# A change to a kernel

A Trainium2 kernel in raw Bass. Each change is traced through the code before it is run; then its result is given, and at the end why.

## The inputs

From the reference program:

~~~python
D_MODEL = 1024
BATCH = 1
SEQ = 256
DEPTH = 1
EPS = 1e-6
D_FF = 2816
MLA_HEADS = 8
MLA_Q_RANK = 384
MLA_KV_RANK = 256
MLA_NOPE = 64
MLA_ROPE = 32
MLA_V = 64
MLA_THETA = 10000.0
MLA_WIDTH = MLA_HEADS * MLA_V
DIL_HEADS = 8
DIL_HEAD_DIM = 64
DIL_PATTERNS = ((128, 1), (512, 4), (2048, 16))
DIL_WIDTH = DIL_HEADS * DIL_HEAD_DIM
ROPE_THETA = 500000.0
ROPE_DIM = DIL_HEAD_DIM // 4
N_BRANCH = 2
Q_BLOCK = 128
NEG = -1e30
IN_SPLITS = (MLA_Q_RANK, MLA_KV_RANK, MLA_ROPE, DIL_WIDTH, DIL_WIDTH, DIL_WIDTH, N_BRANCH * D_MODEL)
IN_DIM = int(sum(IN_SPLITS))
GRID_W = 64
CTX_LEN = 256
CONV_W = 3
M_HEADS = 4
M_HEAD_DIM = 128
M_WIDTH = M_HEADS * M_HEAD_DIM
M_CHUNK = 64
A_HEADS = 4
A_SUB_DIM = 64
A_V_DIM = 2 * A_SUB_DIM
A_WIDTH = A_HEADS * A_V_DIM
ROPE_BASE = 10000.0
ROPE_FREQS = A_SUB_DIM // 4
S_HEADS = 8
S_HEAD_DIM = 64
S_WIDTH = S_HEADS * S_HEAD_DIM
S_GROUPS = 2
S_STATE = 128
S_CHUNK = 64
S_CONV_DIM = S_WIDTH + 2 * S_GROUPS * S_STATE
N_BRANCH_2 = 3
def setup_inputs(seed=0):
    out = dict(first_inputs(seed))
    for name, value in second_inputs(seed + 1).items():
        if name != "x":
            out[name + "_2"] = value
    return out
def setup_inputs(seed=0):
    import zlib
    import numpy as np
    out = dict(_drawn_inputs(seed))
    spreads = {}
    factors = {'ffn2_post_g': 3.69,
     'b_mod_2': 3.35,
     'norm1_g_2': 6.407,
     'norm2_g_2': 5.452,
     'm_conv_w_2': 3.408,
     'm_conv_b_2': 200.0,
     'm_igate_b_2': 200.0,
     'm_fgate_b_2': 2.906,
     'm_norm_g_2': 21.651,
     'a_qnorm_g_2': 8.0,
     'a_knorm_g_2': 8.0,
     'a_lambda_2': 8.0,
     'a_subln_g_2': 22.159,
     's_conv_b_2': 25.104,
     's_d_2': 200.0,
     's_norm_g_2': 8.0}
    for name, (base, spread) in spreads.items():
        noise = np.random.default_rng([zlib.crc32(name.encode()), seed]).standard_normal(out[name].shape)
        drawn = base * np.exp(spread * noise) if base else spread * noise
        out[name] = __import__('jax').numpy.asarray(drawn.astype(out[name].dtype))
    for name, factor in factors.items():
        out[name] = (out[name] * factor).astype(out[name].dtype)
    return out
~~~

## The kernel

This version passes the check below. Parts that the changes do not touch are left out, as marked.

~~~python
from contextlib import ExitStack
import numpy as np
import concourse.bass as bass
from concourse import mybir
F32 = mybir.dt.float32
F32R = mybir.dt.float32r
I32 = mybir.dt.int32
ALU = mybir.AluOpType
ACT = mybir.ActivationFunctionType
AX_X = mybir.AxisListType.X
P = 128
T = 256
TT = 2 * T
# ... lines 14 to 16 left out
FC = FF // P
TILE = 1024
RING = 6
EPS = 1e-6
NEG = -1e30
HEADS = 8
Q_RANK, KV_RANK, NOPE, ROPE_D = 384, 256, 64, 32
SCALE_MLA = float(NOPE + ROPE_D) ** -0.5
# ... lines 25 to 72 left out
AT = {(m, n): t for t, (m, _, n) in enumerate(ORDER)}
# ... lines 74 to 78 left out
    return at, n
VEC, NVEC = columns([
    ("ffn1_pre", 8), ("ffn1_post", 8), ("mix_pre", 8), ("mix_post", 8), ("ffn2_pre", 8), ("ffn2_post", 8),
    ("bgate", 16), ("q_norm", 3), ("kv_norm", 2), ("norm1", 8), ("norm2", 8), ("bmod", 48),
    ("mconv", 24), ("mconv_b", 8), ("mnorm", 4), ("aqn", 1), ("akn", 1), ("subln", 1),
    ("sconv", 24), ("sconv_b", 8), ("sskip", 4), ("snorm", 4), ("fconv", 3 * 2 * FC),
# ... lines 85 to 91 stand in the diff
def table_constants():
    c = np.zeros((P, NCST), np.float32)
    put = lambda name, a: c.__setitem__((slice(0, a.shape[0]), slice(CST[name], CST[name] + a.shape[1])), a)
    put("ident", np.eye(P, dtype=np.float32))
    r = np.zeros((P, ROPE_D), np.float32)
    half = ROPE_D // 2
    for m in range(half):
        r[64 + m + half, m] = -1.0
        r[64 + m, m + half] = 1.0
    put("rot_mla", r)
    r = np.zeros((P, P), np.float32)
# ... lines 103 to 106 left out
    put("rot_dil", r)
    r = np.zeros((P, P), np.float32)
# ... lines 109 to 116 left out
    place = np.stack([t // grid_w, t % grid_w]).astype(np.float32)
    p = np.arange(P)
    ang = place[(p % 64) // 32][:, :] * inv[p % 16][:, None]
    put("cos_att", np.cos(ang).astype(np.float32))
    put("sin_att", np.sin(ang).astype(np.float32))
    f = np.zeros((P, 2), np.float32)
# ... lines 123 to 127 left out
    put("freq", f)
# ... lines 129 to 131 left out
    bias = np.where(count > 0, np.log(np.maximum(count, 1.0)), NEG).astype(np.float32)
    put("dil_bias", bias.reshape(2, P, T).transpose(1, 0, 2).reshape(P, 2 * T))
    s = np.ones((P, 1), np.float32)
    s[0:64] = -1.0
    put("sign", s)
    m = np.ones((P, T), np.float32)
# ... lines 138 to 149 stand in the diff
    return c
def regions(names, start=0):
    at, n = {}, start
    for name, width in names:
        at[name] = (n, width)
        n += width
    return at, n
MEM, END_COMMON = regions([
    ("ring", RING * TILE), ("h", DC * T), ("u", DC * TT), ("vec", NVEC), ("cst", NCST),
    ("hidden", 2 * T), ("silu", 2 * T), ("root", T), ("inv", T), ("ones", P), ("small", 448), ("modc", 96),
    ("scratch", 4096), ("gates", 24 * T)])
SPLIT_AT = MEM["gates"][0]
# ... lines 162 to 165 left out
ARENA_2, END_2 = regions([
# ... lines 167 to 169 left out
ATT, _ = regions([("aq", 1024), ("ak", 2048), ("av", 2048), ("after_av", 16), ("mo", 1024), ("ya", 1024)],
# ... lines 171 to 207 left out
NORM_AT = {name: i for i, name in enumerate(NORMS)}
# ... lines 209 to 211 left out
SQ_BASE = {name: sum(SQUARES.get(m, 4) for m in NORMS[:i]) for i, name in enumerate(NORMS)}
SCALED = ["ffn1_pre", "mix_pre", "ffn2_pre", "norm2"]
POSTS = ["ffn1_post", "mix_post", "ffn2_post"]
FFNS = ["1", "2", "3"]
BANKED = ([f"cq{n}" for n in range(3)] + [f"ckv{n}" for n in range(2)]
          + [f"dq{n}" for n in range(4)] + ["kr"] + [f"dk{n}" for n in range(4)]
          + ["rdq0", "rdq1", "rdk0", "rdk1"] + [f"uk{n}" for n in range(4)] + [f"uq{n}" for n in range(4)]
          + [f"ruq{n}" for n in range(4)] + ["rkr"] + [f"g1_{n}" for n in range(16)]
          + [f"m1_{n}" for n in range(8)]
# ... lines 221 to 229 stand in the diff
    "ish", "krow", "rq", "kb0", "kb1", "kb2", "kb3", "raq0", "raq1", "rak0", "rak1"]
SMALL.sort(key=lambda n: BANK_AT[n])
SMALL_AT = {name: i for i, name in enumerate(SMALL)}
CONV = ([("mk", n, 4 + n) for n in range(4)] + [("mq", n, n) for n in range(4)]
        + [("sx", n, n) for n in range(4)] + [("sb", n, 4 + n) for n in range(2)]
        + [("sc", n, 6 + n) for n in range(2)])
def tile_of(name):
    for m in ("g1_", "g2_"):
# ... lines 238 to 246 left out
def two_blocks(nc, dram):
    with ExitStack() as ctx:
        start = -(-nc.sbuf_base // 32) * 32
        low = ctx.enter_context(nc.sbuf_tensor("low", [P, SPLIT_AT], F32))
        high = ctx.enter_context(nc.sbuf_tensor("high", [P, END_ALL - SPLIT_AT], F32))
        parts = nc.alloc_sbuf_tensor_at("parts", [P, END_PARTS], F32R, offset=start + 4 * SPLIT_AT)
        psum = ctx.enter_context(nc.psum_tensor("psum", [P, 8, 512], F32))
        sems = {}
        def S(name):
            if name not in sems:
                sems[name] = ctx.enter_context(nc.semaphore(name))
            return sems[name]
        def place(at, width):
            if at < SPLIT_AT:
                return low[:, at:at + width]
            return high[:, at - SPLIT_AT:at - SPLIT_AT + width]
# ... lines 263 to 274 left out
        u2 = view(MEM, "u", DC)
        vec = view(MEM, "vec")
        cst = view(MEM, "cst")
# ... lines 278 to 280 left out
        silu = view(MEM, "silu", 2)
# ... lines 282 to 287 left out
        branch_uppers = nc.alloc_sbuf_tensor_at("branch_uppers", [P, 6 * TILE], F32R, offset=start + 4 * (ARENA_2["xdt"][0] - 6 * TILE))
        branch_parts = nc.alloc_sbuf_tensor_at("branch_parts", [P, 6 * 4 * T], F32R,
                                               offset=start + 4 * ARENA_2["xdt"][0])
        bp = branch_parts[:, :].rearrange("p (b x c t) -> p b x c t", b=3, x=2, c=4)
# ... lines 292 to 322 left out
        rq = small[:, 120:136]
# ... lines 324 to 327 left out
        eps = small[:, 440:441]
        row_exp = small[:, 441:442]
        ident = cst[:, CST["ident"]:CST["ident"] + P]
        def c(name, width, a=0, b=P):
            return cst[a:b, CST[name]:CST[name] + width]
        def v(name, i=0, a=0, b=P):
            return vec[a:b, VEC[name] + i:VEC[name] + i + 1]
# ... lines 335 to 354 left out
        mst, ym = A2("mst", 6), A2("ym", 4)
        sx, sB, sC, sz, ys = A2("sx", 4), A2("sB", 2), A2("sC", 2), A2("sz", 4), A2("ys", 4)
        x_tokens = place(ARENA_2["xdt"][0], 2048).rearrange("p (s f) -> p s f", s=4)
        both_ways = [place(at, 1024).rearrange("p (s t) -> p s t", s=4)
                     for at in (ARENA_2["xdt"][0] + 2048, ARENA_2["xdt"][0] + 3072,
                                ARENA_2["mk"][0], ARENA_2["mk"][0] + 1024)]
        sg = place(ARENA_2["sg"][0], 2048).rearrange("p (g s t) -> p g s t", g=2, s=4)
# ... lines 362 to 364 left out
        aq, ak, av, ya = (view(ATT, n, 4) for n in ("aq", "ak", "av", "ya"))
        raw, z, sp, da, bsum, mrow, r0 = (view(ROWS, n) for n in ("raw", "z", "sp", "da", "b", "m", "r0"))
        colr = view(ROWS, "colr", 4)
        sc0 = MEM["scratch"][0]
        arg = low[:, sc0:sc0 + 2048].rearrange("p (x s t) -> p x s t", x=2, s=4)
        wgt = low[:, sc0 + 2048:sc0 + 4096].rearrange("p (x s t) -> p x s t", x=2, s=4)
        prob2 = low[:, sc0:sc0 + 2048].rearrange("p (x b k) -> p x b k", x=2, b=2)
# ... lines 372 to 380 stand in the diff
        cg, ca = (place(ARENA_2["sz"][0] + n * TT, TT).rearrange("p (a b) -> p a b", a=2)
                  for n in range(2))
        def bank_free(eng, name):
            i = BANK_AT[name]
            if i >= 2:
                eng.wait_ge(S(f"bank{i % 2}_read"), i // 2)
        def product_ready(eng, name):
            if name in SMALL_AT:
                eng.wait_ge(S("small_products"), SMALL_AT[name] + 1)
            else:
                eng.wait_ge(S("tiles_used"), tile_of(name) + 1)
        def evacuated(eng, *names):
            for name in names:
                i = BANK_AT[name]
                eng.wait_ge(S(f"bank{i % 2}_read"), i // 2 + 1)
        def bank(name):
            return psum[:, PJ[BANK_AT[name] % 2], :]
        def read_done(name):
            return S(f"bank{BANK_AT[name] % 2}_read")
# ... lines 400 to 413 left out
        def _(sp_):
# ... lines 415 to 420 left out
            with sp_.Fori(1, NT // RING) as i:
                for s in range(RING):
                    sp_.wait_ge(S("tiles_used"), (i - 1) * RING + s + 1)
                    sp_.dma_start(ring[:, s, :], dram["stream"][bass.ds(i * RING + s, 1)].rearrange("a p n -> (a p) n"))\
                       .then_inc(S(f"slot{s}_loaded"), 16)
            for t in range(NT // RING * RING, NT):
                sp_.wait_ge(S("tiles_used"), t - RING + 1)
# ... lines 428 to 433 left out
        def _(pe):
            def tile_wait(t, more=0):
                pe.wait_ge(S(f"slot{t % RING}_loaded"), more * 16 + 16 * (t // RING + 1))
                return ring[:, t % RING, :]
            def cols(t, out, rhs, more=0, chunk_ready=lambda k: None):
                w = tile_wait(t, more)
# ... lines 440 to 442 left out
                mm.then_inc(S("tiles_used"), 1)
# ... lines 444 to 446 left out
            def split_cols(t, out, hi, lo, chunk_ready=lambda k: None):
# ... lines 448 to 451 left out
                mm.then_inc(S("tiles_used"), 1)
# ... lines 453 to 465 left out
            def split_wide(name, toks, hi, lo, banks):
                for kk in range(4):
# ... lines 468 to 475 left out
                    mm.then_inc(S("tiles_used"), 1)
# ... lines 477 to 505 left out
            def ffn(k):
                base = FC * k
                def gate_up(par, t, more=0, hid=None):
                    if hid is not None:
                        pe.wait_ge(S("hidden_ready"), hid)
                    for a in range(2):
# ... lines 512 to 523 left out
                        mm.then_inc(S("tiles_used"), 1)
# ... lines 525 to 532 left out
                                mm.then_inc(S("tiles_used"), 1)
# ... lines 534 to 542 left out
                    mm.then_inc(S("tiles_used"), 1)
# ... lines 544 to 577 left out
            def wide(name, toks, lhs, banks):
                for kk in range(4):
                    w = tile_wait(AT[(name, kk)])
                    for n in range(toks):
                        for j in range(2):
                            mm = pe.matmul(psum[:, banks[n], :], lhs(2 * kk + j, n), w[:, j * 512:(j + 1) * 512],
                                           start=kk + j == 0, stop=kk + j == 4)
                    mm.then_inc(S("tiles_used"), 1)
# ... lines 586 to 596 left out
            def project(name, out=None, rhs=u1k, **kw):
                bank_free(pe, name)
                cols(tile_of(name), bank(name)[:, 0:T] if out is None else out, rhs, **kw)
# ... lines 600 to 643 left out
                mm.then_inc(S("tiles_used" if n == 3 else "small_products"), 1)
# ... lines 645 to 649 left out
            mm.then_inc(S("tiles_used"), 1)
# ... lines 651 to 732 left out
                        mm.then_inc(S("tiles_used"), 1)
# ... lines 734 to 759 left out
                    mm.then_inc(S("tiles_used"), 1)
# ... lines 761 to 775 left out
            both = lambda k: u2[:, k, :]
            lat = lambda k: u2[:, k, T:TT]
# ... lines 778 to 786 left out
            pe.matmul(bank("ish")[0:64, :], ident[:, 16:80], raw[:, :], start=True, stop=True)\
              .then_inc(S("small_products"), 1)
# ... lines 789 to 836 left out
            def m_rows(hd):
                if hd:
                    pe.wait_ge(S("m_args"), 2 * hd)
                for d in range(2):
                    own = slice(32 * d, 32 * d + 32)
# ... lines 842 to 866 left out
            def s_rows(hd):
# ... lines 868 to 871 left out
                else:
                    pe.wait_ge(S("s_args"), 2 * (hd - 1))
                for d in range(2):
                    own = slice(64 + 32 * d, 96 + 32 * d)
# ... lines 876 to 879 left out
            def s_sum_pair(n):
                if n:
                    pe.wait_ge(S("s_out"), 2 * n)
# ... lines 883 to 905 left out
            for n in range(4):
                project(f"g2_{8 + 2 * n}", None, lat)
                s_rows(2 * n + 1)
                project(f"g2_{9 + 2 * n}", None, lat)
# ... lines 910 to 912 left out
            def memory_turn():
                pe.wait_ge(S("s_args"), 16)
# ... lines 915 to 918 left out
                                          m_heads[:, k, hd, :], ident)
                mm.then_inc(S("m_turned"), 1)
            def space_sums():
                pe.wait_ge(S("branch_squares"), 1)
                for f in range(4):
# ... lines 924 to 975 stand in the diff
                    mm = pe.matmul(psum[:, (0 if i % 2 == 0 else 6) + b, :], aq[64 * b:64 * b + 64, hd, j * P:(j + 1) * P],
                                   ak[64 * b:64 * b + 64, hd, :], start=True, stop=True)
                mm.then_inc(S("a_scores"), 1)
            def a_turn(i):
                pe.wait_ge(S("a_probs"), i + 1)
# ... lines 981 to 985 left out
            def a_values(i):
# ... lines 987 to 989 left out
                for s in range(4):
                    mm = pe.matmul(psum[:, 3, 0:P], av[:, s, i // 2 * P:(i // 2 + 1) * P], probt2[:, i % 2, s, :],
# ... lines 992 to 999 left out
            def spread_head(hd):
                pe.wait_ge(S("head_inverses"), 2 if hd == 3 else 1)
                out = head_spread(hd)
                for j in range(2):
                    mm = pe.matmul(out[:, j * P:(j + 1) * P],
                                   head_inverses[:, 2 * hd + j:2 * hd + j + 1].broadcast_to([P, P]), ident,
# ... lines 1006 to 1011 stand in the diff
                if i < 7:
                    project(f"g2_{17 + i}", None, lat)
                a_turn(i)
                if i:
                    a_values(i - 1)
# ... lines 1017 to 1020 left out
            def branch(m, pair, a):
# ... lines 1022 to 1026 left out
                for k in range(4):
                    pe.wait_ge(S("branch_parts"), (1, 3 + k, 2)[s])
                    mm = split_product(branch_bank(pair, m, a), w, slice((4 * a + k) * P, (4 * a + k + 1) * P),
                                       (bp[:, s, 0, k], bp[:, s, 1, k]), k == 0, k == 3)
                if a:
                    mm.then_inc(S("tiles_used"), 1)
# ... lines 1033 to 1046 left out
            pe.wait_ge(S("branches"), 9)
# ... lines 1048 to 1053 left out
            def out_chunks(n, first, last, start):
# ... lines 1055 to 1059 left out
                if last == DC:
                    mm.then_inc(S("tiles_used"), 1)
# ... lines 1062 to 1076 left out
        def _(act):
# ... lines 1078 to 1082 left out
            def square_pair(k, src, scale=1.0, to=sq):
                act.activation(to[:, 2 * k:2 * k + 2, :], src, ACT.Square, scale=scale).then_inc(S("squares"), 1)
            def square_chunk(n, src, scale=1.0, to=sq):
                act.activation(to[:, n, :], src, ACT.Square, scale=scale).then_inc(S("squares"), 1)
            def take_root(name, features):
                i = NORM_AT[name]
                act.wait_ge(S("sums"), i + 1)
                act.activation(roots[:, 2 * i:2 * i + 2], psum[:, SUMS, 2 * i:2 * i + 2], ACT.Sqrt,
                               scale=1.0 / features, bias=eps).then_inc(S("roots"), 2)
            def take_root_deferred(name):
# ... lines 1093 to 1095 left out
                if pre != "mix_pre":
                    act.wait_ge(S("sums"), i + 1)
                    act.activation(roots[:, 2 * i:2 * i + 2], psum[:, SUMS, 2 * i:2 * i + 2], ACT.Sqrt,
                                   scale=1.0 / features).then_inc(S("roots"), 2)
# ... lines 1100 to 1102 left out
                for j in range(2):
                    act.activation(roots[:, 2 * i + j:2 * i + j + 1], psum[:, SUMS, 2 * i + j:2 * i + j + 1], ACT.Sqrt,
                                   scale=1.0 / features, bias=eps_rows[:, e + j:e + j + 1]).then_inc(S("roots"), 1)
            def copy_inverse(name, dst):
                act.wait_ge(S("spread"), NORM_AT[name] + 1)
                act.activation(dst, half_bank(SUMS, 1), ACT.Copy).then_inc(S("inv_copied"), 1)
            def input_upper(k, n, g):
                act.activation(u_hi[:, n, :], h[:, n, :], ACT.Identity, scale=v(g, n)).then_inc(S("input_upper"), 1)
# ... lines 1111 to 1113 left out
            def upper(k, j, more=0):
                t = AT[(f"gate{FFNS[k]}", 0)] + j
                act.wait_ge(S(f"slot{t % RING}_loaded"), more * 16 + 16 * (t // RING + 1))
                if k or j >= RING or not isinstance(more, int):
                    act.wait_ge(S("tiles_used"), more * RING + (t - RING + 1))
# ... lines 1119 to 1147 left out
            def ffn(k, beside=lambda i: None, tail=lambda par: None):
                base = FC * k
                def gate(par, f, reuse, more=None):
                    act.wait_ge(S("gates_scaled"), f + (base + 1))
                    act.activation(silu[:, par, :], silu[:, par, :], ACT.Silu).then_inc(S("silus"), 1)
                feed_forward(k, gate, beside, tail)
            def ffn_conv():
                base = 2 * FC
                def gate(par, f, reuse, more):
                    used = AT[("up3", f)] + 1 if isinstance(f, int) else more * RING + (AT[("up3", 2 + par)] + 1)
                    act.wait_ge(S("tiles_used"), used)
                    act.wait_ge(S("hidden_ready"), f + (base - 1))
                    for s, dst in enumerate((cg, ca)):
                        act.activation(dst[:, par, :], half_bank(PJ[par], s), ACT.Identity,
                                       scale=vec[:, bass.ds(f + (VEC["fconv"] + FC * (2 + s)), 1)])\
# ... lines 1163 to 1170 left out
                act.wait_ge(S("tiles_used"), max([t - RING] + last[-1:]) + 1)
# ... lines 1172 to 1179 left out
            def copy_bank(name, dst, src=None, func=ACT.Copy, **kw):
                product_ready(act, name)
                act.activation(dst, bank(name)[:, 0:T] if src is None else src, func, **kw).then_inc(read_done(name), 1)
# ... lines 1183 to 1221 left out
                        act.wait_ge(S("tiles_used"), AT[(f"down{FFNS[k]}", FC - 1)] + 1)
# ... lines 1223 to 1273 left out
            act.wait_ge(S("tiles_used"), AT[("dv", 3)] + 1)
            for n in range(2):
                act.activation(vd[:, n, :], psum[:, n, :], ACT.Identity,
                               scale=inverses[:, 2 * NORM_AT["mix_pre"] + n:2 * NORM_AT["mix_pre"] + n + 1])\
# ... lines 1278 to 1283 left out
            act.wait_ge(S("tiles_used"), AT[("uv", 0)] + 1)
# ... lines 1285 to 1291 left out
            def exps(k):
# ... lines 1293 to 1296 left out
                for j in range(2):
                    src = sbias[:, k % 2, j, :] if k < 8 else psum[:, k % 2, j * T:(j + 1) * T]
                    act.activation(prob[:, k % 2, j, :], src, ACT.Exp, bias=negmax[:, x + j:x + j + 1],
                                   scale=1.0 if k < 8 else SCALE_MLA, accum_out=den[:, x + j:x + j + 1])\
# ... lines 1301 to 1310 left out
            for k in range(16):
                evacuated(act, f"g1_{k}")
                act.activation(gates[:, k, :], rt[:, k % 2 * T:(k % 2 + 1) * T], ACT.Tanh, scale=0.5,
                               bias=bhalf[:, k:k + 1]).then_inc(S("g1_done"), 1)
# ... lines 1315 to 1328 left out
                    act.wait_ge(S("tiles_used"), AT[("out1", n - 2)] + 1)
# ... lines 1330 to 1335 left out
            act.wait_ge(S("tiles_used"), AT[("out1", 6)] + 1)
            square_chunk(6, out_acc[6], 0.5)
            uppers(1, 3, 4)
            act.wait_ge(S("tiles_used"), AT[("out1", 7)] + 1)
# ... lines 1340 to 1351 left out
            def shift_ctx(i):
                act.wait_ge(S("prescaled"), i + 1)
                act.activation(p2_hi_ctx[:, bass.ds(i, 1), :], u2[:, bass.ds(i, 1), 0:T], ACT.Identity,
                               bias=modc[:, bass.ds(i, 1), 1:2]).then_inc(S("input_uppers"), 1)
# ... lines 1356 to 1380 left out
            def conv(i, between=None):
# ... lines 1382 to 1388 left out
                act.activation(dst, src, ACT.Identity, scale=v(table, 8 + wt)).then_inc(S("conv_center2"), 1)
                evacuated(act, name)
                act.activation(dst, dst, ACT.Silu, bias=v(table + "_b", wt)).then_inc(S("conv_done"), 1)
# ... lines 1392 to 1397 left out
            act.activation(sp, sp, ACT.Ln, bias=1.0).then_inc(S("rows_log"), 1)
# ... lines 1399 to 1402 left out
            act.wait_ge(S("tiles_used"), AT[("mv", 3)] + 1)
# ... lines 1404 to 1413 left out
            act.activation(t0, psum[:, 0, :], ACT.Copy).then_inc(S("cols_copied"), 1)
            act.wait_ge(S("cols_turned"), 3)
            act.activation(m_floor, psum[:, 3, 0:P], ACT.Copy).then_inc(S("cols_copied"), 1)
            for n in range(4):
                copy_bank(f"sz{n}", sz[:, n, :], None, ACT.Silu)
                act.wait_ge(S("x_turned"), n + 1)
                act.activation(x_tokens[:, n, :], psum[:, 3 if n % 2 else 0, :], ACT.Copy).then_inc(S("x_copied"), 1)
            def m_scores(hd):
# ... lines 1422 to 1424 left out
                act.activation(mst[:, 0:4, :], psum[:, 2:4, :], ACT.Copy, scale=SCALE_M).then_inc(S("m_scores_part"), 1)
                act.activation(mst[:, 4:6, :], psum[:, 2, :], ACT.Copy, scale=SCALE_M).then_inc(S("m_scores_copied"), 1)
# ... lines 1427 to 1440 left out
            for i in range(8):
# ... lines 1442 to 1446 left out
                if i >= 6:
                    act.wait_ge(S("sg_ready"), i - 5)
                    act.activation(sg[:, i - 6], psum[:, 2:4, :], ACT.Copy).then_inc(S("sg_copied"), 1)
# ... lines 1450 to 1459 left out
            def s_out(hd):
                r = slice(64 * (hd % 2), 64 * (hd % 2) + 64)
                act.wait_ge(S("s_sums"), hd // 2 * 2 + 2)
                act.activation(ys[r, hd // 2, :], psum[r, 6 + hd % 2, 0:T], ACT.Copy).then_inc(S("s_out"), 1)
            s_exps(0)
            for hd in range(8):
                copy_bank(f"g2_{8 + hd}", gates[:, 8 + hd, :], None, ACT.Tanh, scale=0.5)
# ... lines 1467 to 1469 left out
                    m_squares(3)
                elif hd % 2 == 0:
                    s_out(hd - 2)
                    s_out(hd - 1)
            s_out(6)
# ... lines 1475 to 1506 stand in the diff
                if i >= 2:
                    act.wait_ge(S("a_turned"), i - 1)
                x = 2 * (i % 2)
                for b in range(2):
                    act.activation(prob2[:, i % 2, b, :], psum[:, (0 if i % 2 == 0 else 6) + b, :], ACT.Exp,
                                   bias=negmax[:, x + b:x + b + 1], scale=rq[:, 2 * i + b:2 * i + b + 1],
                                   accum_out=den[:, x + b:x + b + 1]).then_inc(S("a_exps"), 1)
            def head_squares(hd):
                act.wait_ge(S("a_out"), 2 * hd + 2)
                act.activation(sq_heads[:, hd, :], ya[:, hd, :], ACT.Square).then_inc(S("branch_squares"), 1)
            a_exps(0)
            for i in range(8):
                if i < 7:
                    copy_bank(f"g2_{17 + i}", gates[:, 17 + i, :], None, ACT.Tanh, scale=0.5)
# ... lines 1521 to 1527 left out
                act.activation(probt2[:, i % 2], psum[:, 2, :], ACT.Copy).then_inc(S("a_turned_copied"), 1)
# ... lines 1529 to 1533 left out
            def head_root(first, last, count):
                act.wait_ge(S("head_sums"), count)
                act.activation(head_roots[:, 2 * first:2 * last], psum[:, 1 if first == 3 else 0, 2 * first:2 * last],
                               ACT.Sqrt, scale=1.0 / 128, bias=eps).then_inc(S("head_roots"), 1)
            def head_upper(hd):
                act.wait_ge(S("branches"), 6 + hd)
                act.activation(bp[:, 1, 0, hd], ya[:, hd, :], ACT.Copy).then_inc(S("branch_uppers"), 1)
# ... lines 1541 to 1579 left out
        def _(dve):
# ... lines 1581 to 1623 left out
            def lower(k, j, more=0):
                t = AT[(f"gate{FFNS[k]}", 0)] + j
                dve.wait_ge(S("upper_ready"), more * RING + (3 * FC * k + j + 1))
                dve.tensor_tensor(ring_lo[:, j % RING, :], ring[:, t % RING, :], ring_hi[:, j % RING, :],
                                  ALU.subtract).then_inc(S("lower_ready"), 1)
            def lower_hidden(par, count):
                dve.wait_ge(S("hidden_upper"), count + 1)
                dve.tensor_tensor(hidden_lo[:, par, :], hidden[:, par, :], hidden_hi[:, par, :],
                                  ALU.subtract).then_inc(S("hidden_split"), 1)
            def lower_input(k, n, g):
                dve.wait_ge(S("input_upper"), DC * k + n + 1)
                dve.scalar_tensor_tensor(out=u_lo[:, n, :], in0=h[:, n, :], scalar=v(g, n), in1=u_hi[:, n, :],
                                         op0=ALU.mult, op1=ALU.subtract).then_inc(S("input_split"), 1)
# ... lines 1637 to 1677 left out
                    dve.wait_ge(S("tiles_used"), gate_done + 1)
# ... lines 1679 to 1758 left out
                    link(dve.tensor_scalar(ang[:, n, s, :], posf, c("freq", 2)[:, n:n + 1], None, ALU.mult))
# ... lines 1760 to 1773 left out
            def rotate(x, rows, name, sin, cos, t, heads, done):
                product_ready(dve, name)
                width = heads * T
                rot = bank(name)[rows, 0:width].rearrange("p (a b) -> p a b", a=heads)
                wide_ = lambda a: a.unsqueeze(1).broadcast_to([rows.stop - rows.start, heads, T])
                tt = t[rows, 0:width].rearrange("p (a b) -> p a b", a=heads)
                dve.tensor_tensor(tt, rot, wide_(sin), ALU.mult).then_inc(read_done(name), 1)
                link(dve.tensor_tensor(x, x, wide_(cos), ALU.mult))
                evacuated(dve, name)
                dve.tensor_tensor(x, x, tt, ALU.add).then_inc(S(done), 1)
            product_ready(dve, "kr")
            dve.tensor_tensor(kr[64:96, :], bank("kr")[64:96, 0:T], inv_mix[64:96, :], ALU.mult).then_inc(read_done("kr"), 1)
            all_rows, mla_rows = slice(0, P), slice(64, 96)
# ... lines 1787 to 1926 left out
            dve.tensor_scalar(z, raw, c("sign", 1), row_bias, ALU.mult, ALU.add).then_inc(S("rows_z"), 1)
# ... lines 1928 to 1954 left out
            dve.scalar_tensor_tensor(out=r0[0:64, :], in0=bank("ish")[0:64, :], scalar=v("row_ibias", 0, 0, 64),
                                     in1=bsum[0:64, :], op0=ALU.add, op1=ALU.subtract).then_inc(read_done("ish"), 1)
# ... lines 1957 to 1963 left out
            link(dve.tensor_tensor_scan(rowl[64:96, :], c("reset", T, 64, 96), da[64:96, T:TT], 0.0, ALU.mult, ALU.add))
            link(dve.tensor_tensor_scan(rowl[96:P, ::-1], c("reset", T, 96, P)[:, ::-1], da[96:P, 0:T][:, ::-1], 0.0,
                                        ALU.mult, ALU.add))
# ... lines 1967 to 1988 left out
            dve.wait_ge(S("tiles_used"), AT[("sz", 3)] + 1)
# ... lines 1990 to 2035 left out
            def s_args(hd):
                dve.wait_ge(S("s_rows"), hd + 1)
                dve.wait_ge(S("cols_shifted"), 2)
                for d in range(2):
# ... lines 2040 to 2045 left out
                    dve.tensor_tensor(arg[:, d].rearrange("p s (j t) -> p s j t", j=4),
                                      row.unsqueeze(1).broadcast_to([P, 4, 4, CHUNK]),
                                      col.broadcast_to([P, 4, 4, CHUNK]), ALU.add).then_inc(S("s_args"), 1)
# ... lines 2049 to 2070 left out
            for hd in range(8):
                if hd < 7:
                    s_args(hd + 1)
                s_weights(hd)
            dve.wait_ge(S("s_out"), 8)
            for f in range(4):
                link(dve.scalar_tensor_tensor(out=ys[:, f, :], in0=sx[:, f, T:TT], scalar=v("sskip", f), in1=ys[:, f, :],
                                              op0=ALU.mult, op1=ALU.add))
            dve.tensor_tensor(ys, ys, sz, ALU.mult).then_inc(S("ys_done"), 1)
# ... lines 2080 to 2083 left out
               .then_inc(S("m_scaled"), 1)
            dve.wait_ge(S("m_turned"), 1)
            dve.tensor_tensor(ym.rearrange("p (b h) t -> p b (h t)", b=2), psum[:, 2:4, :],
                              mo.rearrange("p (b h) t -> p b (h t)", b=2), ALU.mult).then_inc(S("branches"), 1)
            dve.wait_ge(S("branch_roots"), 1)
            link(dve.reciprocal(hidden, hidden))
# ... lines 2090 to 2118 stand in the diff
                dve.wait_ge(S("a_scores"), i + 1)
                if i >= 2:
                    dve.wait_ge(S("a_exps"), 2 * (i - 1))
                link(dve.tensor_reduce(dmax[:, x:x + 2], psum[:, b:b + 2, :], AX_X, ALU.max))
                dve.scalar_tensor_tensor(out=negmax[:, x:x + 2], in0=dmax[:, x:x + 2], scalar=-1.0,
                                         in1=rq[:, 2 * i:2 * i + 2], op0=ALU.mult, op1=ALU.mult).then_inc(S("a_negmax"), 1)
# ... lines 2125 to 2146 left out
            def head_norm(hd):
                dve.wait_ge(S("head_spread"), max(hd + 1, 2))
                dve.scalar_tensor_tensor(out=ya[:, hd, :], in0=ya[:, hd, :], scalar=g_sub, in1=head_spread(hd),
                                         op0=ALU.mult, op1=ALU.mult).then_inc(S("branches"), 1)
            def head_lower(hd):
                dve.wait_ge(S("branch_uppers"), 3 + hd)
                dve.tensor_tensor(bp[:, 1, 1, hd], ya[:, hd, :], bp[:, 1, 0, hd], ALU.subtract)\
                   .then_inc(S("branch_parts"), 1)
# ... lines 2155 to 2166 left out
            def gated(dst, m, pair):
                s = ["wm", "wat", "ws"].index(m)
                bank_ = psum[:, {"wm": (4, 0), "ws": (5, 1), "wat": (2, 3)}[m][pair % 2], :]
                dve.wait_ge(S("tiles_used"), AT[(m, pair)] + 1)
# ... lines 2171 to 2176 left out
            for pair in range(4):
# ... lines 2178 to 2180 left out
                gated(silu, "ws", pair).then_inc(S("branch_wm_ws"), 1)
# ... lines 2182 to 2189 left out
                else:
                    dve.wait_ge(S("tiles_used"), AT[("wat", 3)] + 1)
# ... lines 2192 to 2203 left out
            for n in range(DC):
                dve.wait_ge(S("tiles_used"), AT[("out2", n if n > 5 else n | 1)] + 1)
# ... lines 2206 to 2218 left out
            for n in range(DC):
                if n < 6:
                    dve.wait_ge(S("down_pairs"), 6 + n // 2 + 1)
                else:
                    dve.wait_ge(S("tiles_used"), AT[("down3", FC - 1)] + 1)
# ... lines 2224 to 2226 left out
        def _(pool):
            def weights_lower(first, last):
                at = lambda t: SPLIT_INDEX[t if isinstance(t, int) else AT[t]]
                for i in range(at(first), at(last) + 1):
                    t = SPLIT_TILES[i]
                    pool.wait_ge(S("weight_uppers"), i + 1)
                    pool.tensor_tensor(tile_lo[:, t % RING, :], ring[:, t % RING, :], weight_place(t),
                                       ALU.subtract).then_inc(S("weights_split"), 1)
                pool.wait_ge(S("weights_split"), at(last) + 1)
            def lower(k, j, more=0):
                t = AT[(f"gate{FFNS[k]}", 0)] + j
                pool.wait_ge(S("upper_ready"), more * RING + (3 * FC * k + j + 1))
                pool.tensor_tensor(ring_lo[:, j % RING, :], ring[:, t % RING, :], ring_hi[:, j % RING, :],
                                   ALU.subtract).then_inc(S("lower_ready_2"), 1)
# ... lines 2241 to 2290 left out
            pool.wait_ge(S("tiles_used"), AT[("down2", FC - 1)] + 1)
# ... lines 2292 to 2358 left out
def _vectors(x):
    vec = np.zeros((P, NVEC), np.float32)
    def put(name, a):
        vec[:a.shape[0], VEC[name]:VEC[name] + a.shape[1]] = a
# ... lines 2363 to 2369 left out
    put("aqn", np.tile(x["a_qnorm_g_2"].reshape(64, 1), (2, 1)))
    put("akn", np.tile(x["a_knorm_g_2"].reshape(64, 1), (2, 1)))
# ... lines 2372 to 2407 left out
~~~

## The check

Each version is built for the chip and then run in the instruction-level simulator with its race detector on. The run must end, and the outputs must be finite and agree with the reference within bounds. A version can fail by a data race, a semaphore race, a deadlock, NaN or inf, wrong values, a read of memory that it has not written, or a refusal by the build. The simulator fills memory that was never written with NaN and refuses most reads of bytes that still belong to an earlier tile.

## Change 1, to the kernel above

~~~diff
--- before.py
+++ after.py
@@ -85,7 +85,7 @@
     ("row_bias", 1), ("row_ibias", 1), ("row_alog", 1), ("cond", 16)])
 CST, NCST = columns([
     ("ident", P), ("rot_mla", ROPE_D), ("rot_dil", P), ("rot_att", P), ("cos_att", T), ("sin_att", T),
-    ("freq", 2), ("dil_bias", 2 * T), ("sign", 1), ("reset", T), ("sel_k", 32), ("sel_kt", 4 * P), ("half", 2)])
+    ("freq", 2), ("dil_bias", 2 * T), ("sign", 1), ("reset", T), ("sel_k", 32), ("sel_kt", P), ("half", 2)])
 ROW_F = (0, 32)
 ROW_I = (16, 48)
 ROW_DT = (64, 96)
@@ -138,12 +138,13 @@
     m[:96, 0::CHUNK] = 0.0
     m[96:, CHUNK - 1::CHUNK] = 0.0
     put("reset", m)
-    k = np.zeros((P, 4, 8), np.float32)
+    k = np.zeros((P, 32), np.float32)
+    k[0:64, 0] = k[64:, 1] = 1.0
+    put("sel_k", k)
+    k = np.zeros((P, P), np.float32)
     for n in range(4):
-        for b in range(2):
-            k[64 * b:64 * b + 64, n, 2 * n + b] = 1.0
-    put("sel_k", k.reshape(P, 32))
-    put("sel_kt", k.transpose(2, 1, 0).reshape(8, 4 * P))
+        k[32 * n, 0:64] = k[32 * n + 1, 64:] = 1.0
+    put("sel_kt", k)
     h = np.zeros((P, 2), np.float32)
     h[0:64, 0] = h[64:, 1] = 1.0
     put("half", h)
@@ -221,9 +222,9 @@
           + ["rows"] + [f"mk{n}" for n in range(4)] + [f"mq{n}" for n in range(4)] + ["ish"]
           + [f"mo{n}" for n in range(4)] + [f"sx{n}" for n in range(4)] + [f"sb{n}" for n in range(2)]
           + [f"sc{n}" for n in range(2)] + [f"sz{n}" for n in range(4)] + [f"g2_{n}" for n in range(16)]
-          + [f"aq{n}" for n in range(4)] + [f"ak{n}" for n in range(4)]
-          + ["krow", "rq", "g2_16", "kb0", "kb1", "kb2", "kb3", "raq0", "raq1", "rak0", "rak1"]
-          + [f"g2_{n}" for n in range(17, 24)])
+          + [f"aq{n}" for n in range(4)] + ["ak0", "raq0", "ak1", "raq1", "ak2", "rak0", "ak3", "rak1",
+                                            "krow", "rq", "kb0", "kb1", "kb2", "kb3"]
+          + [f"g2_{n}" for n in range(16, 24)])
 BANK_AT = {name: i for i, name in enumerate(BANKED)}
 SMALL = ["kr", "rdq0", "rdq1", "rdk0", "rdk1", "uk0", "uk1", "uk2"] + [f"uq{n}" for n in range(4)] + [
     f"ruq{n}" for n in range(4)] + ["rkr"] + [f"m1_{n}" for n in (0, 2, 4, 6)] + [
@@ -372,9 +373,9 @@
         probt2 = low[:, sc0 + 2048:sc0 + 3072].rearrange("p (x s t) -> p x s t", x=2, s=4)
         sqa = low[:, sc0:sc0 + 2048].rearrange("p (a b) -> p a b", a=4)
         sq_heads = place(ARENA_2["xdt"][0] + 6 * TILE, 1024).rearrange("p (a b) -> p a b", a=4)
-        sqq = low[:, sc0 + 2048:sc0 + 3072].rearrange("p (a b) -> p a b", a=4)
-        krow_r = low[0:8, sc0 + 3072:sc0 + 3584]
-        krow_i = low[0:8, sc0 + 3584:sc0 + 4096]
+        sqq = low[:, sc0 + 3072:sc0 + 4096].rearrange("p (a b) -> p a b", a=4)
+        krow_r = place(ARENA_2["xdt"][0] + 2048, 512)
+        krow_i = place(ARENA_2["xdt"][0] + 2560, 512)
         pos_i = A1("kr").bitcast(I32)
         ang = A1("sb", 2, 2)
         posf = rt[:, 0:T]
@@ -924,52 +925,71 @@
                     mm = pe.matmul(psum[:, 6, f // 2 * T:(f // 2 + 1) * T], ones, tmp[:, f, :],
                                    start=f % 2 == 0, stop=f % 2 == 1)
                 mm.then_inc(S("branch_sums"), 1)
+            def turn_pair(name, x):
+                bank_free(pe, name)
+                pe.matmul(bank(name), c("rot_att", P), x, start=True, stop=True).then_inc(S("small_products"), 1)
+            def key_sums():
+                bank_free(pe, "krow")
+                pe.wait_ge(S("k_squares"), 4)
+                for n in range(4):
+                    mm = pe.matmul(bank("krow")[32 * n:32 * n + 32, :], c("sel_k", 32), sqa[:, n, :], start=True, stop=True)
+                mm.then_inc(S("small_products"), 1)
+            def query_sums():
+                bank_free(pe, "rq")
+                pe.wait_ge(S("q_squares"), 4)
+                for hd in range(4):
+                    for j in range(2):
+                        i = 2 * hd + j
+                        mm = pe.matmul(bank("rq")[:, 2 * i:2 * i + 2], sqq[:, hd, j * P:(j + 1) * P], c("half", 2),
+                                       start=True, stop=True)
+                mm.then_inc(S("small_products"), 1)
+            def spread_keys(n):
+                pe.wait_ge(S("k_inverse"), 1)
+                bank_free(pe, f"kb{n}")
+                own = slice(32 * n, 32 * n + 32)
+                pe.matmul(bank(f"kb{n}"), cst[own, CST["sel_kt"]:CST["sel_kt"] + P], krow_i[own, :],
+                          start=True, stop=True).then_inc(S("small_products"), 1)
             for n in range(4):
                 project(f"aq{n}", None, lat)
                 if n == 1:
                     memory_turn()
                 elif n == 2:
                     space_sums()
-            for n in range(4):
-                project(f"ak{n}", bank(f"ak{n}"), both)
-            pe.wait_ge(S("s_args"), 16)
+            project("ak0", bank("ak0"), both)
+            evacuated(pe, "aq0", "aq1")
+            turn_pair("raq0", aq[:, 0:2, :])
+            project("ak1", bank("ak1"), both)
+            evacuated(pe, "aq2", "aq3")
+            turn_pair("raq1", aq[:, 2:4, :])
+            project("ak2", bank("ak2"), both)
+            evacuated(pe, "ak0", "ak1")
+            turn_pair("rak0", ak[:, 0:2, T:TT])
+            project("ak3", bank("ak3"), both)
             pe.wait_ge(S("branches"), 1)
-            wide("av", 4, lambda k, n: u2[:, k, n * P:(n + 1) * P], (0, 1, 2, 3))
-            bank_free(pe, "krow")
-            pe.wait_ge(S("a_squares"), 2)
-            for n in range(4):
-                mm = pe.matmul(bank("krow")[0:8, :], c("sel_k", 32)[:, 8 * n:8 * n + 8], sqa[:, n, :],
-                               start=n == 0, stop=n == 3)
-            mm.then_inc(S("small_products"), 1)
-            bank_free(pe, "rq")
-            for hd in range(4):
-                for j in range(2):
-                    i = 2 * hd + j
-                    mm = pe.matmul(bank("rq")[:, 2 * i:2 * i + 2], sqq[:, hd, j * P:(j + 1) * P], c("half", 2),
-                                   start=True, stop=True)
-            mm.then_inc(S("small_products"), 1)
-            project("g2_16", None, lat)
-            pe.wait_ge(S("k_inverse"), 1)
-            for n in range(4):
-                bank_free(pe, f"kb{n}")
-                pe.matmul(bank(f"kb{n}"), cst[0:8, CST["sel_kt"] + n * P:CST["sel_kt"] + (n + 1) * P], krow_i,
-                          start=True, stop=True).then_inc(S("small_products"), 1)
-            for n in range(2):
-                bank_free(pe, f"raq{n}")
-                pe.wait_ge(S("aq_scaled"), 1)
-                pe.matmul(bank(f"raq{n}"), c("rot_att", P), aq[:, 2 * n:2 * n + 2, :], start=True, stop=True)\
-                  .then_inc(S("small_products"), 1)
-            for n in range(2):
-                bank_free(pe, f"rak{n}")
-                evacuated(pe, "kb2", "kb3")
-                pe.matmul(bank(f"rak{n}"), c("rot_att", P), ak[:, 2 * n:2 * n + 2, T:TT], start=True, stop=True)\
-                  .then_inc(S("small_products"), 1)
+            pe.wait_ge(S("branch_roots"), 1)
+            pe.wait_ge(S("s_out"), 8)
+            for kk in range(4):
+                w = tile_wait(AT[("av", kk)])
+                for n, b in enumerate((6, 7, 2, 3)):
+                    for j in range(2):
+                        mm = pe.matmul(psum[:, b, :], u2[:, 2 * kk + j, n * P:(n + 1) * P], w[:, j * 512:(j + 1) * 512],
+                                       start=kk + j == 0, stop=kk + j == 4)
+                mm.then_inc(S("tiles_used"), 1)
+                if kk == 0:
+                    evacuated(pe, "ak2", "ak3")
+                    turn_pair("rak1", ak[:, 2:4, T:TT])
+                    key_sums()
+                    query_sums()
+                elif kk < 3:
+                    spread_keys(2 * kk - 2)
+                    spread_keys(2 * kk - 1)
             def a_scores(i):
                 hd, j = i // 2, i % 2
-                if i < 2:
+                if i == 0:
                     pe.wait_ge(S("att_roped"), 4)
+                    evacuated(pe, "kb0", "kb1", "kb2", "kb3")
+                elif i == 1:
                     pe.wait_ge(S("av_copied"), 4)
-                    pe.wait_ge(S("s_out"), 8)
                 else:
                     pe.wait_ge(S("a_exps"), 2 * (i - 1))
                 for b in range(2):
@@ -1006,6 +1026,7 @@
                                    start=True, stop=True, skip_group_check=True)
                 mm.then_inc(S("head_spread"), 1)
             a_scores(0)
+            project("g2_16", None, lat)
             for i in range(8):
                 if i < 7:
                     a_scores(i + 1)
@@ -1475,32 +1496,33 @@
             s_out(7)
             act.wait_ge(S("m_squares"), 8)
             act.activation(m_roots, m_square_sums, ACT.Sqrt, scale=1.0 / 128, bias=eps).then_inc(S("m_roots"), 1)
-            copy_bank("aq0", aq[:, 0, :])
+            def queries(n):
+                product_ready(act, f"aq{n}")
+                act.activation(sqq[:, n, :], bank(f"aq{n}")[:, 0:T], ACT.Square).then_inc(S("q_squares"), 1)
+                copy_bank(f"aq{n}", aq[:, n, :], None, ACT.Identity, scale=v("aqn"))
+            queries(0)
             act.wait_ge(S("ys_done"), 1)
             act.activation(tmp[:, 0:4, :], ys, ACT.Square).then_inc(S("branch_squares"), 1)
-            copy_bank("aq1", aq[:, 1, :])
-            copy_bank("aq2", aq[:, 2, :])
+            queries(1)
+            queries(2)
             act.wait_ge(S("branch_sums"), 1)
             act.activation(hidden, psum[:, 6, :], ACT.Sqrt, scale=1.0 / 256, bias=eps).then_inc(S("branch_roots"), 1)
-            copy_bank("aq3", aq[:, 3, :])
+            queries(3)
             for n in range(4):
-                copy_bank(f"ak{n}", ak[:, n, :], bank(f"ak{n}"))
-                if n == 1:
+                product_ready(act, f"ak{n}")
+                act.activation(sqa[:, n, :], bank(f"ak{n}"), ACT.Square).then_inc(S("k_squares"), 1)
+                copy_bank(f"ak{n}", ak[:, n, :], bank(f"ak{n}"), ACT.Identity, scale=v("akn"))
+                if n == 0:
                     act.wait_ge(S("branches"), 1)
                     act.activation(bp[:, 0, 0], ym, ACT.Copy).then_inc(S("branch_uppers"), 1)
-                if n == 2:
+                if n == 1:
                     act.wait_ge(S("branches"), 5)
                     act.activation(bp[:, 2, 0], ys, ACT.Copy).then_inc(S("branch_uppers"), 1)
-            for n in (2, 3):
-                evacuated(act, f"aq{n}", f"ak{n}")
-            act.activation(sqa, ak, ACT.Square).then_inc(S("a_squares"), 1)
-            act.activation(sqq, aq, ACT.Square).then_inc(S("a_squares"), 1)
+            copy_bank("krow", krow_r, bank("krow"), ACT.Sqrt, scale=1.0 / 64, bias=eps)
+            copy_bank("rq", rq, bank("rq")[:, 0:16], ACT.Sqrt, scale=1.0 / 64, bias=eps)
             act.wait_ge(S("tiles_used"), AT[("av", 3)] + 1)
-            for n in range(4):
-                act.activation(av[:, n, :], psum[:, n, :], ACT.Copy).then_inc(S("av_copied"), 1)
-            act.wait_ge(S("branches"), 5)
-            copy_bank("krow", krow_r, bank("krow")[0:8, :], ACT.Sqrt, scale=1.0 / 64, bias=eps[0:8, :])
-            copy_bank("rq", rq, bank("rq")[:, 0:16], ACT.Sqrt, scale=1.0 / 64, bias=eps)
+            for n, b in enumerate((6, 7, 2, 3)):
+                act.activation(av[:, n, :], psum[:, b, :], ACT.Copy).then_inc(S("av_copied"), 1)
             copy_bank("g2_16", gates[:, 16, :], None, ACT.Tanh, scale=0.5)
             def a_exps(i):
                 act.wait_ge(S("a_negmax"), i + 1)
@@ -2090,29 +2112,25 @@
             for f in range(4):
                 dve.scalar_tensor_tensor(out=ys[:, f, :], in0=ys[:, f, :], scalar=v("snorm", f), in1=hidden[:, f // 2, :],
                                          op0=ALU.mult, op1=ALU.mult).then_inc(S("branches"), 1)
-            for n, b, whole in ((1, 0, ym), (2, 2, ys)):
-                dve.wait_ge(S("branch_uppers"), n)
-                dve.tensor_tensor(bp[:, b, 1], whole, bp[:, b, 0], ALU.subtract).then_inc(S("branch_parts"), 1)
-            dve.wait_ge(S("a_squares"), 2)
-            dve.tensor_scalar(aq, aq, v("aqn"), None, ALU.mult).then_inc(S("aq_scaled"), 1)
+            rt2 = place(MEM["silu"][0], 2 * T)
+            for n, (x, name) in enumerate([(aq[:, 0:2, :], "raq0"), (aq[:, 2:4, :], "raq1"),
+                                           (ak[:, 0:2, T:TT], "rak0"), (ak[:, 2:4, T:TT], "rak1")]):
+                if n:
+                    dve.wait_ge(S("att_roped"), n)
+                rotate(x, all_rows, name, c("sin_att", T), c("cos_att", T), rt2, 2, "att_roped")
+                if n < 2:
+                    b, whole = ((0, ym), (2, ys))[n]
+                    dve.wait_ge(S("branch_uppers"), n + 1)
+                    dve.tensor_tensor(bp[:, b, 1], whole, bp[:, b, 0], ALU.subtract).then_inc(S("branch_parts"), 1)
             evacuated(dve, "krow")
             dve.reciprocal(krow_i, krow_r).then_inc(S("k_inverse"), 1)
             evacuated(dve, "rq")
             link(dve.reciprocal(rq, rq))
             link(dve.tensor_scalar(rq, rq, SCALE_64, None, ALU.mult))
+            dve.wait_ge(S("att_roped"), 4)
             for n in range(4):
                 product_ready(dve, f"kb{n}")
-                dve.scalar_tensor_tensor(out=ak[:, n, :], in0=ak[:, n, :], scalar=v("akn"), in1=bank(f"kb{n}"),
-                                         op0=ALU.mult, op1=ALU.mult).then_inc(read_done(f"kb{n}"), 1)
-            rt2 = place(MEM["silu"][0], 2 * T)
-            for n in range(2):
-                if n:
-                    dve.wait_ge(S("att_roped"), 1)
-                rotate(aq[:, 2 * n:2 * n + 2, :], all_rows, f"raq{n}", c("sin_att", T), c("cos_att", T), rt2, 2, "att_roped")
-            for n in range(2):
-                dve.wait_ge(S("att_roped"), 2 + n)
-                rotate(ak[:, 2 * n:2 * n + 2, T:TT], all_rows, f"rak{n}", c("sin_att", T), c("cos_att", T), rt2, 2,
-                       "att_roped")
+                dve.tensor_tensor(ak[:, n, :], ak[:, n, :], bank(f"kb{n}"), ALU.mult).then_inc(read_done(f"kb{n}"), 1)
             def a_maxima(i):
                 x = 2 * (i % 2)
                 b = 0 if i % 2 == 0 else 6
~~~

### Trace

1. Hunks in order.
   - `sel_kt` shrinks from 512 to 128 columns.
   - `sel_k` becomes 32 columns with ones in columns 0 and 1. `sel_kt` gets rows 32n and 32n+1.
   - `BANKED` is reordered after `aq3`.
   - `sqq` moves to scratch +3072. `krow_r` and `krow_i` move to `xdt`+2048 and +2560 with 128 partitions.
   - PE turns q and k early. `av` goes to banks 6, 7, 2, 3 with other products between its tiles, and `g2_16` follows `a_scores(0)`.
   - ACT squares straight from PSUM and applies gains in the copies, with new semaphores `q_squares` and `k_squares`.
   - DVE rotates first, then multiplies keys by `kb`.

2. Key sums. For n = 0..3 the matmul has K=128, M=32, output partitions 32n..32n+31. Row 32n sums input partitions 0..63 and row 32n+1 sums 64..127. The other 30 rows are exact zeros. All four quadrants, 128 partitions × 512, are written, so the full-height `Sqrt` reads nothing unwritten. Can four `start=True` products in one bank harm each other? The Trainium skill's PSUM page makes the zero region bank × written quadrants, and each product here stays in its own quadrant, with no accumulation. Output starts 0/32/64/96 are legal column tiles in the TensorE page. Closed.

3. Spread. `cst[own, ...]` is [32,128] and `krow_i[own]` is [32,512]. Unused rows are sqrt(1e-6)=1e-3, reciprocal 1000, times zero weight = 0, finite. Row 32n feeds outputs 0..63 and row 32n+1 feeds 64..127, as the per-head norm needs. Row start 96 already occurs in `s_rows`, where `own` at d=1 is 96..128. kb0 and kb2 share a bank from different row tiles, but `bank_free` for kb2 waits for DVE's read of kb0.

4. Bank order. With aq0 at b: ak0 b+4, raq0 b+5, ak1 b+6, raq1 b+7, ak2 b+8, rak0 b+9, ak3 b+10, rak1 b+11, krow b+12, rq b+13, kb0..3 b+14..b+17, g2_16 b+18. PE issues: ak0, raq0, ak1, raq1, ak2, rak0, ak3, av tile 0, rak1, krow, rq, av tile 1, kb0, kb1, av tile 2, kb2, kb3, av tile 3, scores 0, g2_16. This agrees, so the sorted `SMALL` counts agree too. Weight tiles are still used as aq, ak, av, g2_16.

5. Deadlock, first part. PE aq2 needs aq0 read; ACT does that before waiting for `ys_done`. `space_sums` needs ACT's square of `ys`, which follows queries(0). ACT queries(2) precedes its wait for `branch_sums`, and PE issued aq2 before the sums. aq3 needs aq1 read, done. raq0 needs aq3 read, which ACT does after `branch_roots`. No cycle.

6. Deadlock, middle. raq1 needs raq0 read by DVE's rotate 0, which needs nothing later. DVE then waits for `branch_uppers` 1, given after ACT ak0 and `branches` 1. rak0 needs raq1 read. DVE then waits for `branch_uppers` 2, given after ACT ak1 and `branches` 5, already supplied. ak3 needs only ak2 read.

7. Deadlock, last part. rak1 needs rak0 read, krow needs ak3 read and `k_squares` 4, rq needs rak1 read. ACT copies krow and rq before it waits for av's last tile, so `k_inverse` can come while PE is between tiles. kb2 needs kb0 read by DVE, after `att_roped` 4, which rotate 3 supplies. `a_scores(0)` waits for all four kb reads. `a_scores(1)` waits for `av_copied` 4, and ACT copies av without needing g2_16. All satisfiable.

8. av banks. Last users: bank 6 held `branch_sums`, read by ACT's `branch_roots`; banks 6/7 held space outputs, closed by `s_out` 8; banks 2/3 held `m_turned`, read by DVE before `branches` 1. PE waits on all three. The removed `s_args` wait of 16 remains in `memory_turn`, earlier on PE, so banks 0/1 are clear for `a_scores(0)`. Are open av groups hurt by products between them? Those use the PJ pair; since g2 projections already run beside banks 0/1, 2/3 and 6/7, the pair is 4/5. a_turn(0) writes bank 2 after a_scores(1)'s `av_copied` wait.

9. `sqq` at scratch +3072..4095 overlaps `wgt` (+2048..4095). ACT's first write follows `s_out(7)`, behind `s_sums` 8, so the last weights have been consumed. `tmp`'s address is left out; four chunks beginning at +2048 would end at 3072, just below `sqq`, and chunks at +0 would meet only `sqa`, whose first write follows `branch_sums`. `sqa` over `arg` is past all exponentials. `prob2` overwrites `sqa` after `a_negmax`, hence after PE's key sums.

10. `krow_r`/`krow_i` cover `xdt`+2048..3071. That was `both_ways[0]`, last read in the space sums, and it is `bp[:,1,0]` later. bp[:,0] covers 0..2047 and bp[:,2] 4096..6143, so the early memory and space parts do not touch it. `head_upper` writes much later, after the kb products fed the scores. Closed.

11. Does the early rotate race with the copies? PE waits `evacuated` for both chunks before each turn, DVE waits for the turn, so ACT's writes and PE's read of x precede DVE's in-place multiply. `rt2` reuse has `att_roped` n = 1, 2, 3. The silu bytes' other users in omitted lines cannot be checked; printed ones come later.

12. Two ACT reads of a projection bank: Square, then the copy that increments. The skill calls ScalarE's queue strict FIFO with completion-attached updates, so PE's reuse follows both.

13. Arithmetic. Squares come from raw products, gains come in the copy, rotation is linear inside a head, and the key inverse is constant over that head for a token. So norm after rotation gives the same keys. Queries still take `rq` as the exp scale. `rq` is written by ACT, inverted and scaled by DVE through `link`, and read by ACT after `a_negmax`.

14. Layout. The 384 fewer constants shift `SPLIT_AT` by 1536 bytes, a multiple of 32, so the aliases keep their alignment. Two semaphores leave and two arrive.

15. The riskiest new access is av into banks 6, 7, 2, 3, closed by `pe.wait_ge(S("branch_roots"), 1)`, `S("s_out"), 8` and `S("branches"), 1`. No printed line yields a fault; the forecast is that the version passes, with residual doubt on omitted aliases.

Verdict before the run: it passes the check (chance of passing: 83 in 100).

### Result

The version passed the check. It also gave the right result on a Trainium2 chip.

## Why change 1 passed

A near version deadlocked:

~~~text
DeadlockException: Deadlock detected!
simulate(): machine quiescent with 36 timeline(s) still parked — deadlock:
  core 0 I-4167: parked on SemWait { wait: SyncWait { sync_type: semaphore, id: 133, ant_name: Some("bank0_read"), wait_mode: sem_ge_imm, wait_value: Some(52), wait_reg: None }, receive_overhead_ns: 29 }
  core 0 I-6911: parked on SemWait { wait: SyncWait { sync_type: semaphore, id: 110, ant_name: Some("tiles_used"), wait_mode: sem_ge_imm, wait_value: Some(235), wait_reg: None }, receive_overhead_ns: 8 }
[cut]
~~~

From that version to this one:

~~~diff
--- before.py
+++ after.py
@@ -1513,8 +1513,8 @@
                 act.activation(sqa[:, n, :], bank(f"ak{n}"), ACT.Square).then_inc(S("k_squares"), 1)
                 copy_bank(f"ak{n}", ak[:, n, :], bank(f"ak{n}"), ACT.Identity, scale=v("akn"))
-                if n == 1:
+                if n == 0:
                     act.wait_ge(S("branches"), 1)
                     act.activation(bp[:, 0, 0], ym, ACT.Copy).then_inc(S("branch_uppers"), 1)
-                if n == 2:
+                if n == 1:
                     act.wait_ge(S("branches"), 5)
                     act.activation(bp[:, 2, 0], ys, ACT.Copy).then_inc(S("branch_uppers"), 1)
@@ -2113,7 +2113,4 @@
                 dve.scalar_tensor_tensor(out=ys[:, f, :], in0=ys[:, f, :], scalar=v("snorm", f), in1=hidden[:, f // 2, :],
                                          op0=ALU.mult, op1=ALU.mult).then_inc(S("branches"), 1)
-            for n, b, whole in ((1, 0, ym), (2, 2, ys)):
-                dve.wait_ge(S("branch_uppers"), n)
-                dve.tensor_tensor(bp[:, b, 1], whole, bp[:, b, 0], ALU.subtract).then_inc(S("branch_parts"), 1)
             rt2 = place(MEM["silu"][0], 2 * T)
             for n, (x, name) in enumerate([(aq[:, 0:2, :], "raq0"), (aq[:, 2:4, :], "raq1"),
@@ -2122,4 +2119,8 @@
                     dve.wait_ge(S("att_roped"), n)
                 rotate(x, all_rows, name, c("sin_att", T), c("cos_att", T), rt2, 2, "att_roped")
+                if n < 2:
+                    b, whole = ((0, ym), (2, ys))[n]
+                    dve.wait_ge(S("branch_uppers"), n + 1)
+                    dve.tensor_tensor(bp[:, b, 1], whole, bp[:, b, 0], ALU.subtract).then_inc(S("branch_parts"), 1)
             evacuated(dve, "krow")
             dve.reciprocal(krow_i, krow_r).then_inc(S("k_inverse"), 1)
~~~

The weakest point is the two-bank rotation once rotary products sit between projections. Counting `BANKED` puts `raq0` at 102, `ak1` at 103, `raq1` at 104 and `ak2` at 105. `bank_free` for `raq1` therefore waits for `bank0_read` 52, which only the DVE read of `raq0` gives.

In the near version DVE waited for both `branch_uppers` before its first `rotate`, while ACT gave the second only after `ak2`. PE issues `ak2` after `turn_pair("raq1", ...)`. So PE waited for DVE, DVE for ACT and ACT for PE. The message shows `bank0_read` wanting 52, which matches that wait exactly. Likely the `tiles_used` 235 wait is ACT's for `ak2`; the message does not name its engine.

Here `rotate` 0 runs first and frees `raq1`. The copy of `ym` follows `ak0` and that of `ys` follows `ak1`, both products issued before `raq1`. By the code, either the ACT move or the DVE move alone would open this cycle (not run). The deciding rule is in the code: `eng.wait_ge(S(f"bank{i % 2}_read"), i // 2)`. The `av` banks are held by the waits on `branch_roots`, `s_out` 8 and `branches` 1.

The trace in hindsight. The forecast was right. Step 6 decided it: `raq1` needs the `raq0` read by rotate 0, and the two `branch_uppers` come after `ak0` and `ak1`. The bank indices of step 4 recount correctly with b = 97.

Step 11 is false in "printed ones come later": `silu` is also written in `gate` inside `ffn(k)`, whose feed-forwards 1 and 2 likely precede this attention; their order is not fully printed.

Step 8's pair 4/5 was inferred, and step 9's address of `tmp` and step 11's remaining users of the silu bytes rested on left-out lines. The pass shows no fault from these in the simulated run and a right result on the chip.

To carry over. When products are inserted into a rotation of two banks, number the new list and check that the reader freeing each bank does not first wait for a copy whose product is issued later.
